# A change to a kernel

A Trainium2 kernel in raw Bass. Each change is traced through the code before it is run; then its result is given, and at the end why.

## The inputs

From the reference program:

~~~python
D_MODEL = 1024
BATCH = 1
SEQ = 1024
DEPTH = 1
GRID_W = 64
CTX_LEN = 256
H_A = 8
KV_A = 2
G_A = H_A // KV_A
DH_A = 64
WINDOW = 128
BLOCK = 128
BAND = BLOCK + 2 * WINDOW
H_B = 8
NOPE_B = 64
ROPE_B = 32
V_B = 64
Q_RANK = 384
KV_RANK = 256
MLA_SCALE = (NOPE_B + ROPE_B) ** -0.5
W_QA = H_A * DH_A
W_KA = KV_A * DH_A
W_VA = KV_A * DH_A
IN_WIDTHS = (W_QA, W_KA, W_VA, Q_RANK, KV_RANK, ROPE_B)
IN_DIM = sum(IN_WIDTHS)
SPLIT_POINTS = tuple(int(v) for v in np.cumsum(IN_WIDTHS)[:-1])
MIX_DIM = H_A * DH_A + H_B * V_B
N_EXPERTS = 16
CAP_FACTOR = 2
D_FF = 512
ROPE_BASE = 10000.0
EPS = 1e-6
CHUNK = 64
GDN_HEADS = 4
GDN_DK = 128
GDN_DV = 128
GDN_CONV = 4
ATT_HEADS = 8
ATT_DH = 64
ATT_BAND = 9
REL_CLIP = 128
D_FF_2 = 2816
FFN_CONV = 3
KEY_A = GDN_HEADS * GDN_DK
VAL_A = GDN_HEADS * GDN_DV
WIDTH_B = ATT_HEADS * ATT_DH
IN_SIZES = (KEY_A, KEY_A, VAL_A, VAL_A, GDN_HEADS, GDN_HEADS,
            WIDTH_B, WIDTH_B, WIDTH_B, D_MODEL, D_MODEL)
D_IN = sum(IN_SIZES)
def setup_inputs(seed=0):
    out = dict(first_inputs(seed))
    for name, value in second_inputs(seed + 1).items():
        if name != "x":
            out[name + "_2"] = value
    return out
def setup_inputs(seed=0):
    import zlib
    import numpy as np
    out = dict(_drawn_inputs(seed))
    spreads = {}
    factors = {'ctx': 2.696,
     'b_mod': 6.66,
     'norm_attn': 8.0,
     'norm_ffn': 6.896,
     'sink': 8.0,
     'q_norm': 8.0,
     'kv_norm': 8.0,
     'w_q_up': 2.856,
     'norm_mix_w_2': 4.714,
     'gdn_norm_w_2': 7.558,
     'norm_ffn_w_2': 13.36,
     'conv_ffn_b_2': 14.256,
     'norm_final_w_2': 7.48,
     'rel_bias_2': 3.419}
    for name, (base, spread) in spreads.items():
        noise = np.random.default_rng([zlib.crc32(name.encode()), seed]).standard_normal(out[name].shape)
        drawn = base * np.exp(spread * noise) if base else spread * noise
        out[name] = __import__('jax').numpy.asarray(drawn.astype(out[name].dtype))
    for name, factor in factors.items():
        out[name] = (out[name] * factor).astype(out[name].dtype)
    return out
~~~

## The kernel

This version passes the check below. Parts that the changes do not touch are left out, as marked.

~~~python
import numpy as np
import concourse.bass as bass
from concourse import mybir
F32 = mybir.dt.float32
BF16 = mybir.dt.bfloat16
U32 = mybir.dt.uint32
I32 = mybir.dt.int32
ALU = mybir.AluOpType
ACT = mybir.ActivationFunctionType
AX = mybir.AxisListType
P = 128
D = 1024
KD = D // P
# ... lines 14 to 34 left out
class Chain:
    def __init__(self, eng, sem):
        self.eng, self.sem, self.n = eng, sem, 0
    def put(self, ins):
        ins.then_inc(self.sem, 1)
        self.n += 1
    def wait(self):
        self.eng.wait_ge(self.sem, self.n)
    def __call__(self, ins):
        self.put(ins)
        self.wait()
# ... lines 46 to 52 left out
    def sem(self, name):
        self.mine.append(self.nc.alloc_semaphore(name))
        return self.mine[-1]
# ... lines 56 to 65 left out
    def bank(self, b, n=BANK):
        return self.ps[:, BANK * b:BANK * b + n]
def transpose_groups(c, name, groups, ident):
    nc = c.nc
    tp, by_act, by_dve = (c.sem(f"{name}_{x}") for x in ("transposed", "out_act", "out_dve"))
    with nc.Block(no_gpsimd_drain=True) as block:
        @block.tensor
        def _(pe):
            for i, (pieces, target, _, _) in enumerate(groups):
                if i >= 8:
                    pe.wait_ge((by_act, by_dve)[i % 2], (i - 8) // 2 + 1)
                for j, piece in enumerate(pieces):
# ... lines 78 to 82 left out
        def _(act):
            for i in range(0, len(groups), 2):
                pieces, target, scale, shift = groups[i]
                act.wait_ge(tp, i + 1)
                src = c.ps[0:target.shape[0], BANK * (i % 8):BANK * (i % 8) + P * len(pieces)]
                nc.scalar.activation(target, src, ACT.Identity, scale=1.0 if scale is None else scale,
                                     bias=0.0 if shift is None else shift).then_inc(by_act, 1)
        @block.vector
        def _(dve):
            for i in range(1, len(groups), 2):
                pieces, target, scale, shift = groups[i]
                dve.wait_ge(tp, i + 1)
                src = c.ps[0:target.shape[0], BANK * (i % 8):BANK * (i % 8) + P * len(pieces)]
                if shift is not None:
                    ins = nc.vector.tensor_scalar(target, src, scale, shift, ALU.mult, ALU.add)
                elif scale is not None:
                    ins = nc.vector.tensor_scalar(target, src, scale, None, ALU.mult)
                else:
                    ins = nc.vector.tensor_copy(target, src)
                ins.then_inc(by_dve, 1)
def mod_sums(nc, out, silu, w):
    for q in range(KD):
        last = nc.tensor.matmul(out[32 * (q % 4):32 * (q % 4) + 32, :], silu[:, q, :], w[:, q, :], start=q < 4, stop=q >= 4, skip_group_check=True)
# ... lines 106 to 116 stand in the diff
        return k.hT[:, q, 0:BANK]
    with nc.Block(no_gpsimd_drain=True) as block:
        @block.sync
        def _(sp):
            sp.dma_start(k.cond[:, :, :], d["cond"]).then_inc(cond_in, 16)
            for t in range(4):
                sp.dma_start(x[:, t, :], d["x"][0, P * t:P * t + P, :]).then_inc(k.tile_in[t], 16)
            for dst, src in k.constants:
                sp.dma_start(dst, src).then_inc(early_in, 16)
# ... lines 126 to 132 stand in the diff
                sp.dma_start(later_x[:, t - 4, :], d["x"][0, P * t:P * t + P, :]).then_inc(k.tile_in[t], 16)
            for i in range(1, 3):
                sp.dma_start(k.w_in[i][:, :, :], d[f"w_in{i}"]).then_inc(k.w_in_in[i], 16)
        @block.scalar
        def _(act):
            act.wait_ge(cond_in, 16)
            act.wait_ge(cleared, 1)
            nc.scalar.activation(k.silu_c[:, :, 0:2], k.cond[:, :, :], ACT.Silu).then_inc(silu, 1)
            for t in range(4):
                act.wait_ge(k.tile_in[t], 16)
                if t:
                    act.wait_ge(squared, t)
                nc.scalar.activation(k.junk[:, :], x[:, t, :], ACT.Square, scale=D ** -0.5, accum_out=k.stat[:, 0, t:t + 1]).then_inc(squared, 1)
                act.wait_ge(squared, t + 1)
                nc.scalar.activation(k.stat[:, 1, t:t + 1], k.stat[:, 0, t:t + 1], ACT.Sqrt, bias=k.eps[:, 0:1]).then_inc(rooted, 1)
# ... lines 148 to 156 stand in the diff
            pe.wait_ge(early_in, 16 * len(k.constants))
            pe.wait_ge(normed, 4)
            for q in range(KD):
                if q >= 3:
                    pe.wait_ge(by_dve if q % 2 == 0 else by_act, (q - 3) // 2 + 1)
                for j in range(4):
                    last = nc.tensor.transpose(turned_at(q)[:, P * j:P * j + P], x[:, j, P * q:P * q + P], k.ident[:, :])
                last.then_inc(turned, 1)
# ... lines 165 to 176 stand in the diff
            nc.vector.memset(k.eps[:, :], EPS)
            nc.vector.memset(k.silu_c[:, :, :], 0.0).then_inc(cleared, 1)
            for t in range(4):
                dve.wait_ge(rooted, t + 1)
                nc.vector.reciprocal(k.stat[:, 2, t:t + 1], k.stat[:, 1, t:t + 1]).then_inc(inverted, 1)
                dve.wait_ge(inverted, t + 1)
                nc.vector.tensor_scalar(x[:, t, :], x[:, t, :], k.stat[:, 2, t:t + 1], None, ALU.mult).then_inc(normed, 1)
            for q in range(1, KD, 2):
                dve.wait_ge(turned, q + 1)
                nc.vector.tensor_copy(rows(q), turned_at(q)).then_inc(by_dve, 1)
# ... lines 187 to 202 stand in the diff
    wm_in, summed, picked, mod_done, ones_made, slab_link = (c.sem(f"side_mod_{s}") for s in ("w_in", "summed", "picked", "done", "ones", "link"))
    FIRST, LAST_SLAB = 4, 10
    mm, vec, copied, sq, scaled, sd, rs, link, turn = (c.sem(f"in_{s}") for s in
                                                       ("product", "rotated", "copied", "squares", "scaled", "root", "recip", "banks", "link"))
    squared, rooted, inverted, normed, turned, by_act, by_dve = (
        c.sem(f"late_rows_{s}") for s in ("squared", "rooted", "inverted", "normed", "turned", "by_act", "by_dve"))
    SET = 4 * BANK
    START = 2
    groups = [(t0, n, q) for t0, n in ((4, 4), (8, 2)) for q in range(KD)]
    slots = {0: (0, 1, 2), 1: (3, 4, 5), 2: (6, 7)}
    def slab_at(t):
        return t - START + FIRST
    def bank_of(i):
        return c.bank((3, 7)[i % 2])[:, 0:P * groups[i][1]]
    def target(i):
        t0, n, q = groups[i]
        return k.hT[:, q, P * t0:P * (t0 + n)] if t0 < NT else k.hcT[:, q, 0:P * n]
    def factors(i):
        t0, n, q = groups[i]
        return (k.scale_a if t0 < NT else k.scale_ac)[:, q:q + 1], k.mod[:, q, t0 // NT:t0 // NT + 1]
    with nc.Block(no_gpsimd_drain=True) as block:
        @block.sync
        def _(sp):
# ... lines 226 to 229 left out
            for s in range(FIRST, LAST_SLAB):
                if s > FIRST:
                    sp.wait_ge(summed, s - FIRST)
                sp.dma_start(slab[:, :, :], d["w_mod"][s]).then_inc(wm_in, 16)
# ... lines 234 to 237 left out
        def _(pe):
            def turn(slot):
                for i in (2 * slot, 2 * slot + 1):
                    t0, n, q = groups[i]
                    pe.wait_ge(normed, t0 + n - 4)
                    if i >= 2:
                        pe.wait_ge((by_act, by_dve)[i % 2], i // 2)
# ... lines 245 to 247 left out
            def side_pick(s):
                part = parts[s % 2]
                pe.wait_ge(summed, s - FIRST + 1)
                if s == FIRST:
                    pe.wait_ge(ones_made, 1)
                    pe.wait_ge(by_act, KD)
                    pe.wait_ge(by_dve, KD)
                if s > FIRST:
                    pe.wait_ge(mod_done, s - FIRST)
                if s < 8:
                    for j in range(4):
                        last = nc.tensor.matmul(c.bank(7)[:, 2 * j:2 * j + 2], part[:, P * j:P * j + P], ones[:, 0:2], start=True, stop=True,
                                                skip_group_check=True)
# ... lines 261 to 263 left out
            for t in range(NK):
# ... lines 265 to 270 left out
                for cut, (i, a, b) in enumerate(cuts):
                    if t == 4 and cut == 0:
                        pe.wait_ge(by_act, KD // 2)
                        pe.wait_ge(by_dve, KD // 2)
# ... lines 275 to 286 left out
        def _(dve):
            step = Chain(dve, turn)
            def rotate(out, src, tmp, table, heads, nf):
                s4 = src.rearrange("p (h a s f) -> p h a s f", h=heads, a=2, s=2)
                t4 = tmp.rearrange("p (h a s f) -> p h a s f", h=heads, a=2, s=2)
                cos = table[:, 0, :].unsqueeze(1).to_broadcast([P, heads, 4 * nf])
                step.put(nc.vector.tensor_tensor(out.rearrange("p (h e) -> p h e", h=heads),
                                                 src.rearrange("p (h e) -> p h e", h=heads), cos, ALU.mult))
                sin = table[:, 1, :].rearrange("p (a s f) -> p a s f", a=2, s=2)
                for s in range(2):
                    step.put(nc.vector.tensor_tensor(t4[:, :, :, s, :], s4[:, :, :, 1 - s, :],
                                                     sin[:, :, s, :].unsqueeze(1).to_broadcast([P, heads, 2, nf]), ALU.mult))
                step.wait()
                return nc.vector.tensor_tensor(out, out, tmp, ALU.add)
            def side_sums(s):
# ... lines 302 to 304 left out
                dve.wait_ge(wm_in, 16 * (s - FIRST + 1))
                if s >= FIRST + 2:
                    dve.wait_ge(picked, s - FIRST - 1)
                slab_step(nc.vector.tensor_scalar(part[:, :], slab[:, 0, :], k.silu_c[:, 0, 0:1], None, ALU.mult))
                for q in range(1, KD - 1):
                    slab_step(nc.vector.scalar_tensor_tensor(part[:, :], slab[:, q, :], k.silu_c[:, q, 0:1], part[:, :], ALU.mult, ALU.add))
                nc.vector.scalar_tensor_tensor(part[:, :], slab[:, KD - 1, :], k.silu_c[:, KD - 1, 0:1], part[:, :], ALU.mult,
                                               ALU.add).then_inc(summed, 1)
            def side_mod(s):
                dve.wait_ge(picked, s - FIRST + 1)
                if s < 8:
                    nc.vector.tensor_tensor(k.mod[:, 4 * s:4 * s + 4, :], c.bank(7)[:, 0:8].rearrange("p (m s) -> p m s", s=2),
                                            k.b_mod[:, 4 * s:4 * s + 4].unsqueeze(2).to_broadcast([P, 4, 2]), ALU.add).then_inc(mod_done, 1)
# ... lines 318 to 322 left out
                if s == 8:
                    dve.wait_ge(mod_done, s - FIRST)
                    nc.vector.scalar_tensor_tensor(k.scale_f[:, :], k.mod[:, 24:32, 0], 1.0, k.norm_ffn[:, :], ALU.add, ALU.mult)
            def normed_rows(first, end):
                for t in range(first, end):
# ... lines 328 to 331 left out
            def turned_out(slot):
# ... lines 333 to 335 left out
                nc.vector.tensor_scalar(target(i), bank_of(i), scale, shift, ALU.mult, ALU.add).then_inc(by_dve, 1)
# ... lines 337 to 365 left out
        def _(act):
            def squares(first, end):
                for t in range(first, end):
# ... lines 369 to 374 left out
            def turned_out(slot):
# ... lines 376 to 378 left out
                nc.scalar.activation(target(i), bank_of(i), ACT.Identity, scale=scale, bias=shift).then_inc(by_act, 1)
# ... lines 380 to 413 left out
def project_latent(c, k, kr4, q_rope):
# ... lines 415 to 421 left out
    first = NT // 2
    def bank(n):
        return c.bank(n % 8)
# ... lines 425 to 433 left out
    with nc.Block(no_gpsimd_drain=True) as block:
        @block.gpsimd
        def _(pool):
            nc.gpsimd.tensor_copy(kr4[:, :, :, :], k.kr_key[:, :, :].unsqueeze(2).to_broadcast([P, NK, 4, ROPE])).then_inc(spread, 1)
        @block.tensor
        def _(pe):
            pe.wait_ge(k.up_in["q"], 16)
            for n, (kind, *at) in enumerate(uses):
                if n >= 8:
                    before = n - 8 - first
# ... lines 444 to 449 left out
                if kind == "rotate":
                    for t in (at[0], at[0] + 1):
                        for q in range(KQ):
                            last = nc.tensor.matmul(bank(n)[:, 256 * (t % 2):256 * (t % 2) + 256], k.cqT[:, q, P * t:P * t + P], k.w_q_up[:, q, 512:768],
                                                    start=q == 0, stop=q == KQ - 1, skip_group_check=True)
# ... lines 455 to 480 left out
        def _(act):
            act.wait_ge(spread, 1)
            for n in range(first, len(uses), 2):
# ... lines 484 to 487 left out
        def _(dve):
            step = Chain(dve, link)
            def rotate(n, t):
# ... lines 491 to 496 left out
                step.put(nc.vector.tensor_tensor(out.rearrange("p (h e) -> p h e", h=HB), src.rearrange("p (h e) -> p h e", h=HB),
                                                 table[:, 0, :].unsqueeze(1).to_broadcast([P, HB, ROPE]), ALU.mult))
                sin = table[:, 1, :].rearrange("p (a s f) -> p a s f", a=2, s=2)
                for s in range(2):
                    step.put(nc.vector.tensor_tensor(o4[:, :, :, s, :], s4[:, :, :, 1 - s, :],
                                                     sin[:, :, s, :].unsqueeze(1).to_broadcast([P, HB, 2, 8]), ALU.mult))
                step.wait()
                twice = lambda x: x.rearrange("p (h e) -> p h e", h=HB).unsqueeze(2).to_broadcast([P, HB, 2, ROPE])
                nc.vector.tensor_tensor(q_rope[:, t, :, :, :], twice(out), twice(k.tmp[:, 0:256]), ALU.add).then_inc(rotated, 1)
            for n in range(first):
# ... lines 507 to 510 left out
            for n in range(first + 1, len(uses), 2):
# ... lines 512 to 523 left out
def attend_pairs(c, k, name, pairs, bufs, bias_in=None, before=None):
# ... lines 525 to 531 left out
    pieces, of_pair, by = [], [], [0, 0]
    for s, pair in enumerate(pairs):
        mine = []
        for i, a in enumerate(range(0, 2 * pair.tiles, 4)):
# ... lines 536 to 545 left out
        at = begin(u) + e * pitch(u) + a
# ... lines 547 to 554 left out
        at = BANK * (TURN + pieces[g][5])
# ... lines 556 to 559 left out
    with nc.Block(no_gpsimd_drain=True) as block:
# ... lines 561 to 563 left out
        def _(pe):
# ... lines 565 to 577 left out
            for s in range(-2, n + 1):
                u = s + 2
                if u < n:
# ... lines 581 to 585 left out
                    for e, a, key in pair.keys:
# ... lines 587 to 593 left out
                        last = nc.tensor.matmul(scores(u, e, a, m), pair.q[e], key, start=bank not in begun, stop=True,
                                                skip_group_check=True)
# ... lines 596 to 601 left out
                    for e, a, mask in pair.masks:
                        last = nc.tensor.matmul(scores(u, e, a, P), k.ident_bf[:, :], mask, start=False, stop=True,
                                                skip_group_check=True)
                    last.then_inc(scored, 1)
                if s >= 1:
# ... lines 607 to 614 left out
                    for j in range(tiles):
                        for e in range(2):
                            last = nc.tensor.matmul(product(v)[64 * e:64 * e + 64, :], pairs[v].values[e][j],
                                             probT[:, v % 2, P * (e * tiles + j):P * (e * tiles + j) + P],
                                             start=j == 0, stop=j == tiles - 1, skip_group_check=True)
# ... lines 620 to 622 left out
        def piece_out(eng, s, e, copy, done, which=(0, 1, 2)):
# ... lines 624 to 631 left out
        def _(dve):
# ... lines 633 to 640 left out
            for s in range(-2, n + 1):
                u = s + 2
                if u < n:
# ... lines 644 to 651 left out
                    else:
# ... lines 653 to 657 left out
                        for e in range(2):
                            step.put(nc.vector.tensor_tensor_reduce(out=pre[:, u % 2, e, 0:m], in0=scores(u, e, 0, m), in1=pair.bias[e],
                                                                    scale=1.0, scalar=NEG, op0=ALU.add, op1=ALU.max,
                                                                    accum_out=st[:, 0, e:e + 1]))
                        step.wait()
# ... lines 663 to 676 left out
        def _(pool):
            for s, pair in enumerate(pairs):
                m = P * pair.tiles
                pool.wait_ge(inverted, s + 1)
                for e in range(2):
                    nc.gpsimd.tensor_tensor(prob[:, s % 3, e, 0:m], prob[:, s % 3, e, 0:m], col[:, s % 4, 0, e:e + 1].to_broadcast([P, m]),
# ... lines 683 to 707 left out
def attend_latent(c, k, name, heads, bufs, d):
# ... lines 709 to 723 left out
    with nc.Block(no_gpsimd_drain=True) as block:
# ... lines 725 to 730 left out
        def _(pool):
            pool.wait_ge(mixed, 4)
            for half in range(2):
                pool.wait_ge(k.w_out_in[half], 16)
                row = k.gate_a[:, BANK * half:BANK * half + BANK].unsqueeze(1).to_broadcast([P, 2, BANK])
# ... lines 736 to 739 left out
        def _(pe):
            def score(p):
# ... lines 742 to 745 left out
                for a in range(0, W, CUT):
                    for e in range(2):
                        half = slice(64 * e, 64 * e + 64)
                        first = a in ((0, 256, 768), (0, 512))[e]
                        if e == 1 and a == 4 * CUT:
                            pe.wait_ge(apart, 2 * p + 1)
                        last = nc.tensor.matmul(scores(e, a, CUT), qn[half, :], kn[half, a:a + CUT], start=first, stop=False, skip_group_check=True)
                        if e == 0 and a == 0:
                            last.then_inc(apart, 1)
                for round_, cuts in enumerate((((1, 0, 1024), (1, 1, 512), (0, 0, 256), (0, 1, 768)),
                                               ((1, 0, 0), (1, 1, 768), (0, 0, 512), (0, 1, 1024)), ((1, 0, 256), (0, 0, 0)))):
                    for e, i, a in cuts:
# ... lines 758 to 760 left out
                        last = nc.tensor.matmul(scores(e, a, CUT), qr[rows, :], kr[rows, a:a + CUT], start=False, stop=True, skip_group_check=True)
# ... lines 762 to 793 left out
            def mix(p):
                pe.wait_ge(out_act, 3 * p + ON_ACT[4])
                pe.wait_ge(out_dve, 2 * p + ON_DVE[3])
                for j in range(NK):
                    for e in range(2):
                        last = nc.tensor.matmul(product()[64 * e:64 * e + 64, :], heads[p].values[e][j],
                                                probT[:, p % 2, P * (NK * e + j):P * (NK * e + j) + P], start=j == 0, stop=j == NK - 1,
                                                skip_group_check=True)
# ... lines 802 to 816 left out
        def _(dve):
            step = Chain(dve, link)
            def maxima(p):
                st = col[:, p % 4]
                dve.wait_ge(begun, p + 1)
                step.put(nc.vector.reduce_max(st[:, 4, 0:1], scores(0, CUT, W - CUT), AX.X))
                dve.wait_ge(scored, p + 1)
                step.put(nc.vector.reduce_max(st[:, 3, :], c.bank(2).rearrange("p (e n) -> p e n", e=2), AX.X))
                for e in range(2):
                    if e:
                        step.put(nc.vector.reduce_max(st[:, 4, 1:2], scores(1, 0, W - CUT), AX.X))
                    step.wait()
# ... lines 829 to 880 left out
def first_attention(c, k, d, upto=99):
# ... lines 882 to 887 left out
    k.w_in = [c.area(f"w_in{i}", F + 20480 + 4096 * i, KD, n) for i, n in enumerate((512, 512, W_IN - 1024))]
# ... lines 889 to 967 left out
def mix_and_route(c, k, d):
# ... lines 969 to 1002 left out
    with nc.Block(no_gpsimd_drain=True) as block:
        @block.sync
        def _(sp):
# ... lines 1006 to 1016 left out
            for i in range(2):
                sp.dma_start(k.gate_slab[i][:, :, :], d["w_mod"][10 + i]).then_inc(slab_in[i], 16)
# ... lines 1019 to 1053 left out
        def _(pe):
            def mix(p, m):
# ... lines 1056 to 1066 left out
                for q in range(4):
                    last = nc.tensor.matmul(c.bank(BANK_OF[m]), x[:, q, :], w[:, q, :], start=q == 0 and m != 2, stop=q == 3,
                                            skip_group_check=True)
# ... lines 1070 to 1078 left out
            def rate(t):
# ... lines 1080 to 1085 left out
                for q in range(KD):
                    last = nc.tensor.matmul(rated_rows(t)[32 * (q % 4):32 * (q % 4) + 32, :], k.w_router[:, q, :], h2T[:, t % 2, q, :],
                                            start=q < 4, stop=q >= 4, skip_group_check=True)
                last.then_inc(rated, 1)
            def pick(t):
                pe.wait_ge(rows_out, t + 1)
                nc.tensor.matmul(c.bank(6 + t // 4)[:, NE * (t % 4):NE * (t % 4) + NE], k.rated[:, t % 2, :], k.pick16[:, :], start=True, stop=True,
                                 skip_group_check=True).then_inc(logits, 1)
# ... lines 1094 to 1126 left out
            for i in range(2):
# ... lines 1128 to 1130 left out
                mod_sums(nc, c.bank(i), k.silu_c, k.gate_slab[i]).then_inc(slab_summed, 1)
# ... lines 1132 to 1136 left out
            for i, (at, src) in enumerate(((0, vals), (0, idxf), (32, rev[0]), (32, rev[1]))):
# ... lines 1138 to 1140 left out
        def _(act):
            def turned_out(t):
# ... lines 1143 to 1145 left out
                for q in range(4):
                    last = nc.scalar.activation(h2T[:, t % 2, q, :], c.ps[:, 4 * BANK + P * q:4 * BANK + P * q + P], ACT.Identity,
                                                scale=k.scale_f[:, q:q + 1], bias=k.mod[:, 16 + q, 0:1])
# ... lines 1149 to 1191 left out
        def _(dve):
# ... lines 1193 to 1196 left out
            def turned_out(t):
# ... lines 1198 to 1200 left out
                for q in range(4, 8):
                    last = nc.vector.tensor_scalar(h2T[:, t % 2, q, :], c.ps[:, 4 * BANK + P * q:4 * BANK + P * q + P], k.scale_f[:, q:q + 1],
                                                   k.mod[:, 16 + q, 0:1], ALU.mult, ALU.add)
# ... lines 1204 to 1212 left out
            def soften(b, part):
                a, s = aff[:, :, 32 * b:32 * b + NE], cols[:, :, 4 * b:4 * b + 4]
                wide = lambda x: x.unsqueeze(2).to_broadcast([P, 4, NE])
# ... lines 1216 to 1272 left out
            for r in range(NR):
                top, left = vals[:, 8 * r:8 * r + 8], affT[:, :] if r else c.bank(6)[0:32 + NE, :]
                step(nc.vector.max(top, left))
                step.put(nc.vector.max_index(idxs[:, 8 * r:8 * r + 8], top, left))
                if r < NR - 1:
                    step(nc.vector.match_replace(affT[:, :], top, left, -1.0))
            step.wait()
            step.put(nc.vector.tensor_copy(rev[0][32:32 + NE, :], vals[32:32 + NE, ::-1]))
            step.put(nc.vector.tensor_copy(rev[1][32:32 + NE, :], idxs[32:32 + NE, ::-1]))
            step(nc.vector.tensor_copy(idxf[0:NE, :], idxs[0:NE, :]))
            dve.sem_inc(ranked, 1)
            dve.wait_ge(listed, 4)
            for b in range(2):
                step.put(nc.vector.tensor_copy(sel[:, b:4:2, :], c.bank(b)[:, 0:2 * NE].rearrange("p (i e) -> p i e", e=NE)))
            step.wait()
            step.put(nc.vector.tensor_tensor(k.valT[:, :], sel[:, 0, :], sel[:, 1, :], ALU.max))
            step.put(nc.vector.tensor_tensor(sel[:, 4, :], sel[:, 0, :], sel[:, 1, :], ALU.is_ge))
# ... lines 1290 to 1292 left out
            dve.sem_inc(chosen, 1)
PLACED = 4
def experts(c, k, d):
# ... lines 1296 to 1302 left out
    with nc.Block(no_gpsimd_drain=True) as block:
# ... lines 1304 to 1388 left out
        def _(act):
            def turned(e):
# ... lines 1391 to 1393 left out
                for q in range(4, 8):
                    last = nc.scalar.activation(xT[:, e % 2, q, :], c.ps[:, P * q:P * q + P], ACT.Identity,
                                                scale=k.scale_f[:, q:q + 1], bias=k.mod[:, 16 + q, 0:1])
# ... lines 1397 to 1410 left out
        def _(dve):
            def turned(e):
# ... lines 1413 to 1415 left out
                for q in range(4):
                    last = nc.vector.tensor_scalar(xT[:, e % 2, q, :], c.ps[:, P * q:P * q + P], k.scale_f[:, q:q + 1],
                                                   k.mod[:, 16 + q, 0:1], ALU.mult, ALU.add)
# ... lines 1419 to 1442 left out
def join_blocks(c, k, d, loads, x, xw, junk, stat, hT, w_z, w_ba, ring, ring_in, ba_rows, z, w_v, T, T3):
    nc = c.nc
    squared, weighed, weighed_sq, rooted, inverted, scaled, passed, rooted2, inverted2, normed, turned, by_act, by_dve = (
        c.sem(f"join_{s}") for s in ("squared", "weighed", "weighed_squared", "rooted", "inverted", "scaled", "passed", "rooted2", "inverted2",
                                     "normed", "turned", "by_act", "by_dve"))
# ... lines 1448 to 1454 left out
    with nc.Block(no_gpsimd_drain=True) as block:
        @block.sync
        def _(sp):
# ... lines 1458 to 1461 left out
            for i in range(2):
                sp.dma_start(ring[i][:, :, :], d["w_feat"][i]).then_inc(ring_in[i], 16)
# ... lines 1464 to 1490 left out
        def _(act):
# ... lines 1492 to 1499 left out
            def turned_out(t):
# ... lines 1501 to 1503 left out
                last.then_inc(by_act, 1)
# ... lines 1505 to 1536 left out
        def _(dve):
# ... lines 1538 to 1543 left out
            def first(t):
# ... lines 1545 to 1564 left out
            def turned_out(t):
# ... lines 1566 to 1570 left out
                last.then_inc(by_dve, 1)
# ... lines 1572 to 1574 left out
            for t in range(NT + 1):
# ... lines 1576 to 1585 left out
                if t < NT:
                    first(t)
            turned_out(NT - 1)
            dve.wait_ge(by_act, NT)
            dve.wait_ge(by_dve, NT)
# ... lines 1591 to 1600 left out
            for t in range(NT):
                dve.wait_ge(copied, t + 1)
                nc.vector.tensor_tensor(z[:, t], z[:, t], k.gdn_norm[:, :].unsqueeze(1).to_broadcast([P, GH, P]), ALU.mult).then_inc(gated, 1)
        @block.tensor
        def _(pe):
            def turn(t):
# ... lines 1607 to 1609 left out
                if t >= 2:
                    pe.wait_ge(by_act, t - 1)
                    pe.wait_ge(by_dve, t - 1)
# ... lines 1613 to 1615 left out
            def gate(t):
                if t == 0:
                    pe.wait_ge(k.w_z_in, 16)
                pe.wait_ge(by_act, t + 1)
                pe.wait_ge(by_dve, t + 1)
# ... lines 1621 to 1624 left out
                elif t in (4, 5):
                    pe.wait_ge(by_act, NT - 1)
                    pe.wait_ge(by_dve, NT - 1)
# ... lines 1628 to 1637 left out
            for t in range(NT):
# ... lines 1639 to 1641 left out
                if t == 5:
                    pe.wait_ge(by_act, NT)
                    pe.wait_ge(by_dve, NT)
                    pe.wait_ge(k.second_in, 16 * (len(loads) + 1))
                    for half in range(2):
                        for q in range(KD):
                            g = 32 * (q % 4)
                            last = nc.tensor.matmul(c.bank(6 + half)[g:g + 32, :], w_ba[:, q, :], hT[:, q, BANK * half:BANK * half + BANK],
                                                    start=q < 4, stop=q >= 4, skip_group_check=True)
                    last.then_inc(ba_made, 1)
                if t == 6:
                    pe.wait_ge(ba_out, 1)
                    for i in range(NT):
                        last = nc.tensor.matmul(c.bank(0)[:, 8 * i:8 * i + 8], ba_rows[:, i // 4, P * (i % 4):P * (i % 4) + P], k.pick8[:, :], start=True,
                                                stop=True, skip_group_check=True)
                    last.then_inc(ba_picked, 1)
def first_experts(c, k, d):
# ... lines 1659 to 1662 left out
    at = F + 23552
# ... lines 1664 to 1669 left out
    k.gate_slab, k.gate_part = [c.area(f"gate_slab{i}", F + a, KD, BANK) for i, a in enumerate((1024, 5120))], [c.area("gate_part0", k.silu_rows_at + 392, BANK),
# ... lines 1671 to 1679 left out
    k.expert_w = ([c.area(f"expert_wg{i}", F + a, KD, FF) for i, a in enumerate((25600, 38832, 5120))],
                  [c.area(f"expert_wu{i}", F + a, KD, FF) for i, a in enumerate((29696, 42928, 9216))],
                  [c.area(f"expert_wd{i}", F + a, KF, D) for i, a in enumerate((33792, 1024, 13312))])
# ... lines 1683 to 1701 left out
class Filler:
    def __init__(self, c, k, hT, ring, stage, qkT, d, last_kept):
        self.c, self.k, self.hT, self.ring, self.stage, self.qkT, self.d = c, k, hT, ring, stage, qkT, d
# ... lines 1705 to 1710 left out
        at = max(self.points.values(), default=0)
# ... lines 1712 to 1714 left out
    def multiply(self, pe, key):
        nc = self.c.nc
        while self.n < self.points[key]:
# ... lines 1718 to 1724 left out
            last = nc.tensor.matmul(self.c.bank(6 + half), self.ring[:, f % 2, q, :], self.hT[:, q, BANK * half:BANK * half + BANK],
# ... lines 1726 to 1743 left out
    def load_weights(self, sp, f):
        if f >= 2:
            sp.wait_ge(self.product, 2 * (f - 1))
        sp.dma_start(self.ring[:, f % 2, :, :], self.d["w_qkb"][f]).then_inc(self.w_in[f % 2], 16)
# ... lines 1748 to 1750 left out
def delta_features(c, k, d, hT, w, w_in, qv, kT, v_tile, acc, u, sq, T, T3, S, part, rows, w_v):
# ... lines 1752 to 1770 left out
        flat, at = qv[:, :, :, :, :].rearrange("p h t r n -> p (h t r n)"), 2 * P * (NT * h + t0) - CHUNK
        last = 2 * P * (NT * h + NT - 1) + CHUNK
# ... lines 1773 to 1785 left out
        at = (2 * f + g) * K + K - 1 - j
        return k.conv_taps[:, at:at + 1]
    with nc.Block(no_gpsimd_drain=True) as block:
# ... lines 1789 to 1818 left out
        def _(pe):
            for f in range(N):
                pe.wait_ge(w_in[f % 2], 16 * (f // 2 + 1))
                for m in ORDER:
# ... lines 1823 to 1833 left out
                    for q in range(4):
                        last = nc.tensor.matmul(product(f, m), wt[:, q, :], x[:, q, :], start=q == 0 and m != 2, stop=q == 3,
                                                skip_group_check=True)
                    last.then_inc(made, 1)
                    if m == 5 and 1 <= f < 5:
# ... lines 1839 to 1841 left out
                        for i in range(4):
                            last = nc.tensor.matmul(c.bank(7)[32 * i:32 * i + 32, :], k.ones[:, 0:32], sq[:, i // 2, H * (i % 2):H * (i % 2) + H],
                                                    start=True, stop=True, skip_group_check=True)
                        last.then_inc(summed, 1)
                    if m == 4 and 1 <= f < 5:
                        pe.wait_ge(rows_out, f)
                        for j in range(4):
                            last = nc.tensor.matmul(c.bank(6)[:, 16 * (f - 1) + 4 * j:16 * (f - 1) + 4 * j + 4], rows[:, P * j:P * j + P], k.pick4[:, :],
                                                    start=True, stop=True, skip_group_check=True)
# ... lines 1851 to 1919 left out
def delta_tokens(c, k, d, hT, w_v, v, qv, kT, v_tile, kd, kbg, vb, rows, fill):
    nc = c.nc
    rows_link = c.sem("first_rows_link")
    linear, exped, logged, gated, sums, exponents, scaled = (c.sem(f"gates_{s}") for s in ("linear", "exp", "log", "gate", "sums", "exponents",
# ... lines 1924 to 1929 left out
    col = lambda r, t: G[:, r, GH * t:GH * t + GH].unsqueeze(2).to_broadcast([P, GH, P])
    hd = lambda x: x.rearrange("p (h n) -> p h n", h=GH)
    flat = qv[:, :, :, :, :].rearrange("p h t r n -> p (h t r n)")
    with nc.Block(no_gpsimd_drain=True) as block:
# ... lines 1934 to 1941 left out
        def _(pe):
# ... lines 1943 to 1952 left out
            for t in range(2, NT):
# ... lines 1954 to 1957 left out
                if t == 2:
# ... lines 1959 to 1961 left out
                    last.then_inc(sums, 1)
# ... lines 1963 to 1995 left out
        def _(dve):
# ... lines 1997 to 2012 left out
            dve.wait_ge(sums, 1)
# ... lines 2014 to 2019 left out
            dve.sem_inc(exponents, 1)
# ... lines 2021 to 2035 left out
def delta_inverse(c, k, qv, kT, kbg, vb, PT, w, fill, gates_turned):
    nc = c.nc
    spread, made, exps, exps_q, paired, at, placed, masked, one, base, t1, t1_out, z, sub, fin, uv_out, wt_out, link = (
        c.sem(f"inv_{s}") for s in ("spread", "made", "decay", "decay_q", "paired", "rows", "placed", "masked", "first", "base", "t1", "t1_out",
# ... lines 2040 to 2043 left out
    def bank(t, b, n=W):
        return c.bank(3 * (t % 2) + b, n)
# ... lines 2046 to 2059 left out
    with nc.Block(no_gpsimd_drain=True) as block:
# ... lines 2061 to 2068 left out
        def _(pool):
            step = Chain(pool, link)
            def rows(t):
                pool.wait_ge(made, t - 1)
                decay_rows(nc, k, step, gtri, gK, gQ, t)
                pool.sem_inc(spread, 1)
            def mask(t, l):
# ... lines 2076 to 2080 left out
                nc.gpsimd.tensor_tensor(hd(Lm[:, t % 2, l % RING, :]), hd(LT[:, t % 2, :]),
                                        k.level[:, l, :].unsqueeze(1).to_broadcast([P, GH, C]), ALU.mult).then_inc(masked, 1)
# ... lines 2083 to 2272 left out
def gated_norm(c, k, o, z, tmp, cols, oaT, loads, fill, values_in):
    nc = c.nc
    sums, rooted, link, made, turned, out_act, out_dve = (c.sem(f"gnorm_{s}") for s in ("sums", "root", "link", "made", "turned", "out_act", "out_dve"))
# ... lines 2276 to 2279 left out
    with nc.Block(no_gpsimd_drain=True) as block:
# ... lines 2281 to 2289 left out
        def _(dve):
# ... lines 2291 to 2295 left out
            step.wait()
            dve.sem_inc(sums, 1)
# ... lines 2298 to 2322 left out
        def _(act):
            act.wait_ge(sums, 1)
# ... lines 2325 to 2332 left out
def mix_branches(c, k, d, hT, aT, bT, big, small, S, T, Ta, Tb, part, pr, sig, w_o, x, slot, xn, norm_row, stat, junk, hT3, ffn_w, ffn_S, WT, copies):
# ... lines 2334 to 2340 left out
    squared, rooted, inverted, normed, turned, by_act, by_dve = (
        c.sem(f"x3_{s}") for s in ("squared", "rooted", "inverted", "normed", "turned", "by_act", "by_dve"))
# ... lines 2343 to 2400 left out
    with nc.Block(no_gpsimd_drain=True) as block:
# ... lines 2402 to 2477 left out
        def _(pe):
            def turn(n):
                pe.wait_ge(normed, n + 1)
                if n:
                    pe.wait_ge(by_act, n)
                    pe.wait_ge(by_dve, n)
# ... lines 2484 to 2486 left out
            for g in range(N):
                arrived(pe, g)
                for m in ORDER:
# ... lines 2490 to 2504 left out
                    for q in range(kt(g)):
                        last = nc.tensor.matmul(product(g, m), wt[:, q, :], b[:, q, :], start=q == 0 and m != 2, stop=q == kt(g) - 1,
                                                skip_group_check=True)
# ... lines 2508 to 2552 left out
        def _(act):
            def turned_out(n):
                t = TILES[n]
                act.wait_ge(turned, n + 1)
                nc.scalar.activation(hT3[:, 0:4, P * t:P * t + P], c.bank(4).rearrange("p (q n) -> p q n", q=4), ACT.Identity).then_inc(by_act, 1)
# ... lines 2558 to 2592 left out
        def _(dve):
# ... lines 2594 to 2625 left out
            def turned_out(n):
                t = TILES[n]
                dve.wait_ge(turned, n + 1)
                nc.vector.tensor_copy(hT3[:, 4:8, P * t:P * t + P], c.bank(5).rearrange("p (q n) -> p q n", q=4)).then_inc(by_dve, 1)
# ... lines 2630 to 2711 left out
def ffn_up(c, k, d, hT, raw, L1, L2, X2, act, acc, u, corners, T, part, chain, down):
# ... lines 2713 to 2758 left out
        b, half = {1: (0, 0), 6: (0, 0), 7: (0, 0), 2: (1, 0), 5: (1, 1), 3: (2, 0), 4: (2, 1)}[n]
# ... lines 2760 to 2767 left out
    with nc.Block(no_gpsimd_drain=True) as block:
# ... lines 2769 to 2803 left out
        def _(pool):
            def plain_sum(p, i, wait=None):
                for fi in range(2):
                    if wait is not None:
                        pool.wait_ge(w_summed, wait + fi + 1)
# ... lines 2809 to 2853 left out
        def _(pe):
# ... lines 2855 to 2872 left out
            def split(p, m):
# ... lines 2874 to 2880 left out
                for n in (1, 2, 5, 6, 3, 4, 7):
# ... lines 2882 to 2886 left out
                    for q in range(2):
                        last = nc.tensor.matmul(split_out(m, n), wt[:, q, :], x[:, q, :], start=q == 0 and n not in (6, 7), stop=q == 1,
                                                skip_group_check=True)
# ... lines 2890 to 3054 left out
def ffn_down(c, k, d, act_rows, last_rows, w, sums, x, stat, junk, out):
# ... lines 3056 to 3088 left out
    with nc.Block(no_gpsimd_drain=True) as block:
# ... lines 3090 to 3112 left out
        def _(pool):
            for i, s in enumerate(with_sum):
# ... lines 3115 to 3120 left out
                nc.gpsimd.tensor_tensor(sums[:, i % 4, :], one(s % N), two(s % N), op).then_inc(a_summed, 1)
# ... lines 3122 to 3226 left out
def second_block(c, k, d, out):
    nc = c.nc
    at = [k.F2]
    def put(name, *shape, dtype=F32):
        n = int(np.prod(shape)) * (2 if dtype == BF16 else 4) // 4
        t = c.area("s_" + name, at[0], *shape, dtype=dtype)
        at[0] += -(-n // 8) * 8
        return t
# ... lines 3235 to 3258 left out
    M = A + 8192
# ... lines 3260 to 3262 left out
    ring = [c.area(f"feat_ring{i}", M + 12288 + 2048 * i, 2 * KD, P) for i in range(2)]
# ... lines 3264 to 3276 left out
    side = M + 36864
# ... lines 3278 to 3402 left out
def constants(c, k, d):
    at = [0]
    def put(name, *shape, dtype=F32, parts=P):
        n = int(np.prod(shape)) * (2 if dtype == BF16 else 4) // 4
        t = c.area(name, at[0], *shape, dtype=dtype, parts=parts)
        at[0] += -(-n // 8) * 8
        return t
    k.constants, k.late_constants = [], []
# ... lines 3411 to 3420 left out
    k.b_mod, k.norm_attn, k.norm_ffn = loaded("b_mod", 32), loaded("norm_attn", KD), loaded("norm_ffn", KD)
# ... lines 3422 to 3427 left out
    k.silu_c = c.area("silu_c", k.silu_rows_at, KD, 32)
# ... lines 3429 to 3431 left out
    k.mod = put("mod", 32, 2)
    k.scale_a, k.scale_ac, k.scale_f = put("scale_a", KD), put("scale_ac", KD), put("scale_f", KD)
# ... lines 3434 to 3458 left out
def columns(v):
# ... lines 3460 to 3518 left out
~~~

## The check

Each version is built for the chip and then run in the instruction-level simulator with its race detector on. The run must end, and the outputs must be finite and agree with the reference within bounds. A version can fail by a data race, a semaphore race, a deadlock, NaN or inf, wrong values, a read of memory that it has not written, or a refusal by the build. The simulator fills memory that was never written with NaN and refuses most reads of bytes that still belong to an earlier tile.

## Change 1, to the kernel above

~~~diff
--- before.py
+++ after.py
@@ -106,11 +106,10 @@
     return last
 def first_rows(c, k, d, x, later_x, ring, part):
     nc = c.nc
-    cond_in, early_in, wm_in = c.sem("cond_in"), c.sem("constants_in"), [c.sem(f"wmod_in{i}") for i in range(4)]
+    cond_in, early_in, wm_in = c.sem("cond_in"), c.sem("constants_in"), [c.sem(f"wmod_in{i}") for i in range(5)]
     cleared, silu, sums, copied, columns, link, scales = (c.sem(f"mod_{s}") for s in ("cleared", "silu", "sums", "copied", "columns", "link", "scales"))
     squared, rooted, inverted, normed, turned, by_act, by_dve = (
         c.sem(f"rows_{s}") for s in ("squared", "rooted", "inverted", "normed", "turned", "by_act", "by_dve"))
-    ACT_SCALES = (3, 5, 7)
     def turned_at(q):
         return c.bank(5 + q % 3)
     def rows(q):
@@ -126,7 +125,8 @@
             for s in range(3):
                 sp.dma_start(ring[:, s, :, :], d["w_mod"][s]).then_inc(wm_in[s], 16)
             sp.wait_ge(sums, 1)
-            sp.dma_start(ring[:, 0, :, :], d["w_mod"][3]).then_inc(wm_in[3], 16)
+            for half in range(2):
+                sp.dma_start(ring[:, 0, 4 * half:4 * half + 4, :], d["w_mod"][3][:, 4 * half:4 * half + 4, :]).then_inc(wm_in[3 + half], 16)
             sp.dma_start(k.w_in[0][:, :, :], d["w_in0"]).then_inc(k.w_in_in[0], 16)
             sp.wait_ge(sums, 3)
             for t in range(4, NT):
@@ -148,9 +148,9 @@
             for q in range(0, KD, 2):
                 act.wait_ge(turned, q + 1)
                 nc.scalar.activation(rows(q), turned_at(q), ACT.Identity).then_inc(by_act, 1)
-            act.wait_ge(scales, 1)
-            act.wait_ge(by_dve, KD // 2)
-            for q in ACT_SCALES:
+            for half, q in enumerate((3, 7)):
+                act.wait_ge(by_dve, q // 2 + 1)
+                act.wait_ge(scales, half + 1)
                 nc.scalar.activation(rows(q), rows(q), ACT.Identity, scale=k.scale_a[:, q:q + 1], bias=k.mod[:, q, 0:1])
         @block.tensor
         def _(pe):
@@ -165,12 +165,20 @@
             pe.wait_ge(silu, 1)
             for s in range(4):
                 pe.wait_ge(wm_in[s], 16)
-                mod_sums(nc, c.bank(s), k.silu_c, ring[:, s % 3, :, :]).then_inc(sums, 1)
+                for q in range(KD):
+                    if s == 3 and q == 4:
+                        pe.wait_ge(wm_in[4], 16)
+                    last = nc.tensor.matmul(c.bank(s)[32 * (q % 4):32 * (q % 4) + 32, :], k.silu_c[:, q, :], ring[:, s % 3, q, :], start=q < 4, stop=q >= 4,
+                                            skip_group_check=True)
+                last.then_inc(sums, 1)
                 pe.wait_ge(copied, s + 1)
+                if s == 3:
+                    pe.wait_ge(scales, 1)
                 for m in range(4 * s, 4 * s + 4):
                     last = nc.tensor.matmul(c.bank(4)[:, 2 * m:2 * m + 2], part[:, s, P * (m % 4):P * (m % 4) + P], k.pick[:, :], start=True, stop=True,
                                             skip_group_check=True)
-            last.then_inc(columns, 1)
+                if s >= 2:
+                    last.then_inc(columns, 1)
         @block.vector
         def _(dve):
             step = Chain(dve, link)
@@ -187,16 +195,21 @@
             for s in range(4):
                 dve.wait_ge(sums, s + 1)
                 nc.vector.tensor_copy(part[:, s, :], c.bank(s)).then_inc(copied, 1)
-            dve.wait_ge(early_in, 16 * len(k.constants))
-            dve.wait_ge(columns, 1)
-            step(nc.vector.tensor_tensor(k.mod[:, 0:16, :], c.bank(4)[:, 0:32].rearrange("p (m s) -> p m s", s=2),
-                                         k.b_mod[:, 0:16].unsqueeze(2).to_broadcast([P, 16, 2]), ALU.add))
-            nc.vector.scalar_tensor_tensor(k.scale_a[:, :], k.mod[:, 8:16, 0], 1.0, k.norm_attn[:, :], ALU.add, ALU.mult)
-            step(nc.vector.scalar_tensor_tensor(k.scale_ac[:, :], k.mod[:, 8:16, 1], 1.0, k.norm_attn[:, :], ALU.add, ALU.mult))
-            dve.sem_inc(scales, 1)
-            dve.wait_ge(by_act, KD // 2)
-            for q in range(KD):
-                if q not in ACT_SCALES:
+                if s < 2:
+                    continue
+                first, end, at = ((0, 12, 0), (12, 16, 4))[s - 2]
+                if s == 2:
+                    dve.wait_ge(early_in, 16 * len(k.constants))
+                dve.wait_ge(columns, s - 1)
+                step(nc.vector.tensor_tensor(k.mod[:, first:end, :], c.bank(4)[:, 2 * first:2 * end].rearrange("p (m s) -> p m s", s=2),
+                                             k.b_mod[:, first:end].unsqueeze(2).to_broadcast([P, end - first, 2]), ALU.add))
+                for out, side in ((k.scale_a, 0), (k.scale_ac, 1)):
+                    step.put(nc.vector.scalar_tensor_tensor(out[:, at:at + 4], k.mod[:, 8 + at:12 + at, side], 1.0, k.norm_attn[:, at:at + 4],
+                                                            ALU.add, ALU.mult))
+                step.wait()
+                dve.sem_inc(scales, 1)
+                dve.wait_ge(by_act, KD // 2)
+                for q in range(at, at + 3):
                     nc.vector.tensor_scalar(rows(q), rows(q), k.scale_a[:, q:q + 1], k.mod[:, q, 0:1], ALU.mult, ALU.add)
 def project_in(c, k, d, x, junk, slab, parts, ones):
     nc = c.nc
~~~

### Trace

1. The hunks in order.
 - Semaphores: `wm_in` grows from four to five; `ACT_SCALES` goes.
 - Sync: the load of slab 3 into ring slot 0 is split into two halves, on `wm_in[3]` and `wm_in[4]`.
 - ACT: scales rows 3 and 7, each after its own `by_dve` and `scales` values.
 - PE: `mod_sums` is written out with a wait on `wm_in[4]` at s=3, q=4; a wait `scales >= 1` precedes the last picks; `columns` is incremented at s=2 and s=3.
 - DVE: `k.mod`, `scale_a` and `scale_ac` are made in two parts (mod 0:12 and 12:16); rows 0..2 and then 4..6 are scaled.

2. Slab load. `sp.wait_ge(sums, 1)` precedes both halves. `sums` reaches 1 on the q=7 matmul of s=0, and the Trainium skill's TensorE page says that matmuls start and complete in program order, so all reads of slot 0 are over. Half 0 fills q 0..3 and half 1 fills q 4..7, from the same ranges of `d["w_mod"][3]`; both sides are [128, 4, 512]. Could completions of the two DMAs mix in one count? Each has its own semaphore, waited at the full 16.

3. PE sums. For s=0,1,2 only `wm_in[s]` is waited, and the condition `s == 3 and q == 4` is false. For s=3 the slot is 3 % 3 = 0; q 0..3 run after `wm_in[3]`, q 4..7 after `wm_in[4]`. Output quadrants are 32*(q%4), with `start=q < 4`: the first write in each quadrant clears and the second accumulates. That is the old `mod_sums` body with identical operands. `last` is the q=7 matmul, so `sums` still counts one per slab: 1, 2, 3, 4.

4. Bank 4. The picks write columns 2m:2m+2. At s=2, m=8..11 end at column 24 and `columns` becomes 1. DVE then reads `c.bank(4)[:, 0:24]`. Could the s=3 picks into columns 24:32 of the same bank collide with this read? PE has `pe.wait_ge(scales, 1)` before them. DVE issues `dve.sem_inc(scales, 1)` only after `step(...)` on the mod add and then `step.wait()`, so the read of the bank has completed. Meanwhile PE may run the s=3 sums, but these write bank 3, which DVE touches only after `sums` reaches 4. The second read, columns 24:32, waits `columns >= 2`, incremented on m=15. Earlier columns losing their bits through a later `start=True` lose no data.

5. Deadlock through the new PE wait. DVE at s=2 needs `sums` 3, `early_in`, `columns` 1 and `by_act` 4.
 - `columns` 1 needs `copied` 3, which DVE gives at the top of that trip.
 - `by_act` 4 comes from ACT's even-row copies, issued before ACT's first `scales` wait. These need only `turned`, from transposes that precede the sums on PE. Those transposes in turn need DVE's odd copies, issued before its s loop.
 - DVE increments `scales` before it waits on `by_act`.
 - At s=3 DVE waits `sums` 4; PE provides that before waiting on `copied` 4 and `scales` 1.
 - SP needs `sums` 1 and later 3, both independent of the s=3 slab.
 No cycle exists.

6. Values and indices. At s=2, (first, end, at) = (0, 12, 0): mod 0:12, viewed [P, 12, 2], with `b_mod` broadcast to the same shape. Scales 0:4 come from mod 8:12, which are present. At s=3, (12, 16, 4): the bank slice is 24:32, viewed [P, 4, 2]; scales 4:8 come from mod 12:16. Shifts for rows 0..7 are mod 0..7, all made in the first part. `side` 0 feeds `scale_a` and `side` 1 feeds `scale_ac`. `early_in` is waited before `b_mod` and `norm_attn` are first read.

7. Same-engine reads on DVE. The mod add is followed by its link wait; both scale ops are put on the chain and then waited. The row scaling reads `scale_a` after that.
 Row 5 is new to DVE: `rows(5)` is written by DVE's own `tensor_copy` (`by_dve` = 3), formerly scaled by ACT after a `by_dve` wait. Is its in-place read ordered? No DVE wait on `by_dve` is printed. Between the two lie the part copies: the s=3 copy increments `copied` to 4, PE waits for that and then raises `columns` to 2, and DVE waits for `columns` 2. The VectorE queue is strict FIFO, and per the Trainium skill's VectorE page an intervening op removes the stale read. Here several later ops have completed and been waited on, so the copy of row 5 has landed. The old code relied on the same order for `scale_a`: that op had no increment, and ACT read it after a later op's wait. Row 1 closes likewise.
 Rows 0, 2, 4 and 6 come from ACT and are covered by `by_act >= 4`.

8. ACT tail. For (half 0, q=3), `by_dve >= 2`: q=1 gives 1 and q=3 gives 2, so row 3 is present; `scales >= 1` covers `scale_a[3]` and mod 3. For q=7, `by_dve >= 4` and `scales >= 2` cover row 7, `scale_a[7]` and mod 7. DVE may write `scale_a[4:8]` or mod 12:16 while ACT reads column 3: the bytes are disjoint. ACT owns {3, 7} and DVE {0, 1, 2, 4, 5, 6}: each row is scaled exactly once, and no two engines scale the same row.

9. Legality and resources. Each DVE op has at most one PSUM tensor input. PSUM outputs are written only by matmuls, within one bank. One more semaphore is added; the total cannot be formed from the printed lines, but growth is one. `scales` and `columns` are monotonic, each raised by one engine, with thresholds 1 and 2.

10. Weighing. No step left a fault standing. The riskiest new access is the s=3 pick into bank 4 beside DVE's first read of it, closed by `pe.wait_ge(scales, 1)`. Second is DVE's read of `rows(5)`, closed by the wait on `columns` 2 and the link waits. The version is expected to pass.

Verdict before the run: it passes the check (chance of passing: 91 in 100).

### Result

The version passed the check.

## Why change 1 passed

A near version failed with a semaphore race:

~~~text
SemaphoreRace: PE (I-234) waits for semaphore $123 wmod_in3 >= 16, which can be met by SP (I-101) (incremented it to 16) and also by SP (I-102) (incremented it to 32): on hardware the wait may pass after either.
~~~

From that version to this one:

~~~diff
--- before.py
+++ after.py
@@ -107,5 +107,5 @@
 def first_rows(c, k, d, x, later_x, ring, part):
     nc = c.nc
-    cond_in, early_in, wm_in = c.sem("cond_in"), c.sem("constants_in"), [c.sem(f"wmod_in{i}") for i in range(4)]
+    cond_in, early_in, wm_in = c.sem("cond_in"), c.sem("constants_in"), [c.sem(f"wmod_in{i}") for i in range(5)]
     cleared, silu, sums, copied, columns, link, scales = (c.sem(f"mod_{s}") for s in ("cleared", "silu", "sums", "copied", "columns", "link", "scales"))
     squared, rooted, inverted, normed, turned, by_act, by_dve = (
@@ -127,5 +127,5 @@
             sp.wait_ge(sums, 1)
             for half in range(2):
-                sp.dma_start(ring[:, 0, 4 * half:4 * half + 4, :], d["w_mod"][3][:, 4 * half:4 * half + 4, :]).then_inc(wm_in[3], 16)
+                sp.dma_start(ring[:, 0, 4 * half:4 * half + 4, :], d["w_mod"][3][:, 4 * half:4 * half + 4, :]).then_inc(wm_in[3 + half], 16)
             sp.dma_start(k.w_in[0][:, :, :], d["w_in0"]).then_inc(k.w_in_in[0], 16)
             sp.wait_ge(sums, 3)
@@ -168,5 +168,5 @@
                 for q in range(KD):
                     if s == 3 and q == 4:
-                        pe.wait_ge(wm_in[s], 32)
+                        pe.wait_ge(wm_in[4], 16)
                     last = nc.tensor.matmul(c.bank(s)[32 * (q % 4):32 * (q % 4) + 32, :], k.silu_c[:, q, :], ring[:, s % 3, q, :], start=q < 4, stop=q >= 4,
                                             skip_group_check=True)
~~~

The easiest place to break was the split load of slab 3. Two DMAs fill the halves of ring slot 0, and the tensor engine starts on q 0..3 before the second half is needed. `.then_inc(wm_in[3 + half], 16)` gives each half its own semaphore: `pe.wait_ge(wm_in[s], 16)` at s=3 covers half 0 only, and `pe.wait_ge(wm_in[4], 16)` before q=4 covers half 1.

The near version put both halves on `wm_in[3]` and waited for 16, then 32. The message names I-101 and I-102 as able to meet the wait of I-234 for 16. The differing lines are exactly these.

The deciding rule stands in the message. The Trainium skill's DMA page gives its ground: a DMA's 16 increments come from engines that finish independently, so early completions of the second half can fill the count while part of the first has not landed. The wait for 32 was sound, since only both full counts reach it. No chip run was made of either version.

Next in risk is bank 4: `pe.wait_ge(scales, 1)` holds back the s=3 picks until the vector engine's first read of that bank is done.

The trace in hindsight. The forecast was right. Step 2 decided it: it asked whether the completions of the two DMAs could mix in one count and closed it with "Each has its own semaphore, waited at the full 16", which is the line the near version lacked. Step 10 ranked the bank 4 picks first, though the near run shows a fault at the slab load. The pass agrees with the absence of a cycle in step 5 and of a bank or row race in steps 4, 7 and 8, in the simulator only. Step 2's slab shape, [128, 4, 512], rests on left-out lines.

To carry over. When one DMA is split so that a consumer can start on the first part, check that each part's completion has its own semaphore, or that the other part's increments are ordered after the wait or after the first part's increments: otherwise a wait for the first 16 on a shared one can be met by the other part's increments.
